# A change to a kernel

A Trainium2 kernel in raw Bass. Each change is traced through the code before it is run; then its result is given, and at the end why.

## The inputs

From the reference program:

~~~python
D_MODEL = 1024
BATCH = 1
SEQ = 256
DEPTH = 1
DEC_BATCH = 1
DEC_SEQ = 32
PAST_LEN = 512
CHUNK = 64
MIX_WIDTH = D_MODEL
GLA_HEADS = 4
GLA_VALUE_WIDTH = MIX_WIDTH // 2
GLA_KEY_WIDTH = GLA_VALUE_WIDTH // 2
GLA_HEAD_K = GLA_KEY_WIDTH // GLA_HEADS
GLA_HEAD_V = GLA_VALUE_WIDTH // GLA_HEADS
GLA_LOW_RANK = 16
GLA_GATE_NORMALIZER = 16.0
FOX_WIDTH = MIX_WIDTH - GLA_VALUE_WIDTH
FOX_HEAD_DIM = 64
FOX_HEADS = FOX_WIDTH // FOX_HEAD_DIM
FOX_Q_BLOCK = 128
IN_WIDTH = 2 * GLA_KEY_WIDTH + 2 * GLA_VALUE_WIDTH + GLA_LOW_RANK + 3 * FOX_WIDTH + FOX_HEADS
N_EXPERTS = 64
N_GROUPS = 8
TOPK_GROUPS = 4
TOP_K = 8
D_EXPERT = 256
D_SHARED = 256
ROUTED_SCALE = 2.5
EXPERT_BLOCK = 256
NORM_EPS = 1e-6
kernel_name = 'gla_fox_moe_adaln_stream_step'
_drawn_inputs = setup_inputs
def setup_inputs(seed: int = 0) -> dict:
    key = jax.random.key(seed)
    ks = jax.random.split(key, 32)
    def nrm(k, shape, s):
        return jax.random.normal(k, shape, jnp.float32) * s
    nl, d = DEPTH, D_MODEL
    return {
        'x_prompt': nrm(ks[0], (BATCH, SEQ, d), 1.0),
        'x_sample': nrm(ks[1], (DEC_BATCH, DEC_SEQ, d), 1.0),
        'state_gla': nrm(ks[2], (nl, DEC_BATCH, GLA_HEADS, GLA_HEAD_K, GLA_HEAD_V), 1.0),
        'cache_fox_k': nrm(ks[3], (nl, DEC_BATCH, PAST_LEN, FOX_HEADS, FOX_HEAD_DIM), 1.0),
        'cache_fox_v': nrm(ks[4], (nl, DEC_BATCH, PAST_LEN, FOX_HEADS, FOX_HEAD_DIM), 1.0),
        'cache_fox_logf': jax.nn.log_sigmoid(3.0 + nrm(ks[5], (nl, DEC_BATCH, PAST_LEN, FOX_HEADS), 1.0)),
        'c_prompt': nrm(ks[6], (BATCH, d), 1.0),
        'c_sample': nrm(ks[7], (DEC_BATCH, d), 1.0),
        'w_ada': nrm(ks[8], (nl, d, 6 * d), 0.5 * d ** -0.5),
        'b_ada': nrm(ks[9], (nl, 6 * d), 0.02),
        'g_norm_mix': 1.0 + nrm(ks[10], (nl, d), 0.05),
        'g_norm_ffn': 1.0 + nrm(ks[11], (nl, d), 0.05),
        'w_in': nrm(ks[12], (nl, d, IN_WIDTH), d ** -0.5),
        'w_gla_gk2': nrm(ks[13], (nl, GLA_LOW_RANK, GLA_KEY_WIDTH), GLA_LOW_RANK ** -0.5),
        'b_gla_gk': nrm(ks[14], (nl, GLA_KEY_WIDTH), 0.02),
        'g_gla_out': 1.0 + nrm(ks[15], (nl, GLA_HEAD_V), 0.05),
        'b_fox_f': jax.random.uniform(ks[16], (nl, FOX_HEADS), jnp.float32, 1.0, 5.0),
        'g_fox_out': 1.0 + nrm(ks[17], (nl, FOX_WIDTH), 0.05),
        'w_out': nrm(ks[18], (nl, MIX_WIDTH, d), MIX_WIDTH ** -0.5),
        'w_router': nrm(ks[19], (nl, d, N_EXPERTS), d ** -0.5),
        'b_router': nrm(ks[20], (nl, N_EXPERTS), 0.01),
        'w_exp_gate': nrm(ks[21], (nl, N_EXPERTS, d, D_EXPERT), d ** -0.5),
        'w_exp_up': nrm(ks[22], (nl, N_EXPERTS, d, D_EXPERT), d ** -0.5),
        'w_exp_down': nrm(ks[23], (nl, N_EXPERTS, D_EXPERT, d), D_EXPERT ** -0.5),
        'w_sh_gate': nrm(ks[24], (nl, d, D_SHARED), d ** -0.5),
        'w_sh_up': nrm(ks[25], (nl, d, D_SHARED), d ** -0.5),
        'w_sh_down': nrm(ks[26], (nl, D_SHARED, d), D_SHARED ** -0.5),
        'g_final': 1.0 + nrm(ks[27], (d,), 0.05),
    }
def setup_inputs(seed=0):
    import zlib
    import numpy as np
    out = dict(_drawn_inputs(seed))
    spreads = {}
    factors = {'cache_fox_logf': 2.96, 'b_gla_gk': 4.904, 'g_gla_out': 2.952, 'g_fox_out': 3.51}
    for name, (base, spread) in spreads.items():
        noise = np.random.default_rng([zlib.crc32(name.encode()), seed]).standard_normal(out[name].shape)
        drawn = base * np.exp(spread * noise) if base else spread * noise
        out[name] = jnp.asarray(drawn.astype(out[name].dtype))
    for name, factor in factors.items():
        out[name] = (out[name] * factor).astype(out[name].dtype)
    return out
~~~

## The kernel

This version passes the check below. Parts that the changes do not touch are left out, as marked.

~~~python
from contextlib import ExitStack
import concourse.bass as bass
from concourse import mybir
ALU = mybir.AluOpType
ACT = mybir.ActivationFunctionType
AX = mybir.AxisListType.X
F32 = mybir.dt.float32
BF16 = mybir.dt.bfloat16
F32R = mybir.dt.float32r
I32 = mybir.dt.int32
P = 128
D = 1024
KC = D // P
NP_, NS_ = 256, 32
N = NP_ + NS_
TN = [128, 128, 32]
T0 = [0, 128, 256]
# ... lines 18 to 21 left out
E, DE = 64, 256
# ... lines 23 to 26 left out
BLK = 64
CAP = 64
MAXB = -(-N // CAP)
PAIRS = E // 2
C_GQ, C_GK, C_GV, C_GG, C_LR, C_FQ, C_FK, C_FV, C_FF = 0, 256, 512, 1024, 1536, 1552, 2064, 2576, 3088
SLOT = 2048
def layer(nc, x_prompt, x_sample, state_gla, cache_fox_k, cache_fox_v, cache_fox_logf, c_prompt, c_sample,
# ... lines 34 to 37 left out
    place = {"at": nc.sbuf_base + (-nc.sbuf_base) % 64}
    def sb_at(name, shape, dt, at):
        return nc.alloc_sbuf_tensor_at(name, shape, dt, offset=at)
    def sb(name, shape, dt=F32):
# ... lines 42 to 44 left out
        at = place["at"]
        place["at"] = at + size + (-size) % 64
        return sb_at(name, shape, dt, at)
    ident = sb("ident", [P, P])
# ... lines 49 to 51 left out
    before = sb("before", [P, P])
# ... lines 53 to 69 left out
    w_rt = sb("w_rt", [P, KC, E])
# ... lines 71 to 76 left out
    base = place["at"]
    RING = base
    NSLOT = 12
    FRONT = 6
    ring = [sb_at(f"ring{i}", [P, SLOT], F32, RING + 8192 * i) for i in range(NSLOT)]
# ... lines 82 to 129 left out
    ada_row = sb("ada_row", [P, 512])
    assert place["at"] <= nc.sbuf_usable_end, (place["at"], nc.sbuf_usable_end)
    place["at"] = RING + 8192 * NSLOT
# ... lines 133 to 138 stand in the diff
    top = sb("top", [P, 3 * NG, 8])
    gs = sb("gs", [P, 3, NG])
    t8 = sb("t8", [P, 3, 8])
# ... lines 142 to 147 left out
    posm = sb("posm", [P, 3, E + 2])
    w_hl = sb("w_hl", [P, 3, 2, E + 2], F32R)
    iota = sb("iota", [P, MAXB * CAP])
    iota_i = sb("iota_i", [P, MAXB * CAP], I32)
    mcount = sb("mcount", [1, PAIRS])
    nx = sb("nx", [1, PAIRS])
    nxc = sb("nxc", [1, PAIRS])
    table = sb("table", [1, 2 * PAIRS + E + 2], I32)
    tie_i = sb("tie_i", [E, E + 1], I32)
    tie = sb("tie", [E, E + 1])
    e_col = sb("e_col", [E, 1])
    key = sb("key", [E, E + 1])
    rank = sb("rank", [E, 1])
    c_col = sb("c_col", [E, 1])
    onehot = sb("onehot", [E, E])
    h2hl = sb("h2hl", [P, 5, KC, P], F32R)
# ... lines 164 to 180 left out
    bank = [psum[:, 512 * i:512 * i + 512] for i in range(8)]
# ... lines 182 to 184 left out
        return ctx.enter_context(nc.semaphore(name))
    s = {n: sem(n) for n in (
        "x_in c_in small_in cache_in state_in consts zeros xT_ps xT_ok sq_ok ssq_ps rstd_ok rinv_ok xn_ok sc_ok gains_in row_zeros ada_row ada_T ada_ok "
# ... lines 188 to 195 stand in the diff
    wo = w_out[0].rearrange("(j p) n -> p j n", p=P)
    GROUPS = [C_GQ, C_GV, C_GG, C_FQ, C_FK, C_FV]
    pieces = []
    for k in range(KC):
        pieces.append((wa[:, k, 0:2048], 1))
    for c in GROUPS:
        pieces.append((wi[:, :, c:c + 512], 2))
# ... lines 203 to 207 left out
    at, slots_of, loads, owner, waits_of, turn = 0, [], [0] * NSLOT, {}, [], []
    for n, (_, w) in enumerate(pieces):
        assert w == 1 or at % 2 == 0
        sl = [(at + i) % FRONT for i in range(w)]
        at += w
        waits_of.append(max([owner[q] for q in sl if q in owner], default=-1))
        for q in sl:
            owner[q] = n
        slots_of.append(sl)
# ... lines 217 to 234 stand in the diff
        (g_mix[:, :], g_norm_mix[0].rearrange("(p k) -> p k", k=KC)),
        (g_ffn[:, :], g_norm_ffn[0].rearrange("(p k) -> p k", k=KC)),
        (g_fin[:, :], g_final.rearrange("(p k) -> p k", k=KC)),
# ... lines 238 to 269 left out
    def each_block(eng, b, body):
        further, first = pair_blocks(eng, b)
        with eng.If(further > 0):
            with eng.Fori(0, further) as j:
                body(eng.snap(first + j), j, False)
        body(eng.snap(first + further), further, True)
# ... lines 276 to 290 left out
    def _(sp):
        for i, (src, tn) in enumerate(((x_prompt[0, 0:128], 128), (x_prompt[0, 128:256], 128), (x_sample[0], 32))):
            sp.dma_start(x_tok[0:tn, i, :], src).then_inc(s["x_in"], 16)
        for n, (src, w) in enumerate(pieces):
            if waits_of[n] >= 0:
                m = waits_of[n]
                if FIRST_WIN <= m < FIRST_R1:
                    sp.wait_ge(s["wlo_ok"], 2 * (m - FIRST_WIN) + 2)
                else:
                    sp.wait_ge(s["w_used"], m + 1 if m < FIRST_WIN else m + 1 - len(GROUPS))
# ... lines 301 to 303 left out
            sp.dma_start(dst, src).then_inc(ring_in[slots_of[n][0]], 16)
        sp.wait_ge(s["x1_ok"], KC)
        sp.wait_ge(s["kv_out"], 96)
        sp.wait_ge(s["st_out"], 64)
        sp.wait_ge(s["f_out"], 32)
        for q, w, k in ((0, w_sh_gate, KC), (1, w_sh_up, KC), (2, w_sh_down, 2)):
            sp.dma_start(ring[SHARED + q][:, :], w[0].rearrange("(p k) n -> p (k n)", k=k)).then_inc(ring_in[SHARED + q], 16)
        GATE_UP, DOWN = ((0, w_exp_gate, KC), (1, w_exp_up, KC)), ((2, w_exp_down, 2),)
        def expert(u, e, parts):
            for q, w, k in parts:
# ... lines 314 to 320 stand in the diff
        sp.wait_ge(s["table_ok"], 1)
        with sp.Fori(1, PAIRS // 2) as it:
            for u in range(2):
                further, first = pair_blocks(sp, it * 2 + (u - 2))
                done = sp.snap(first + further + 1)
                ab = [expert_at(sp, it * 4 + (2 * u + x), E - 1) for x in range(2)]
                sp.wait_ge(s["pgu_ps"], done)
                for x in range(2):
                    expert(2 * u + x, ab[x], GATE_UP)
                sp.wait_ge(s["yd_ps"], done)
# ... lines 331 to 333 left out
    def _(act):
# ... lines 335 to 337 left out
        act.activation(scT[:, :, :].rearrange("p k g -> p g k"), cT[:, :, :], ACT.Silu).then_inc(s["sc_ok"], 1)
# ... lines 339 to 450 left out
        for k in range(KC):
            act.wait_ge(s["x1_ok"], k + 1)
            act.activation(sq1[:, k, :], xT[:, k, :], ACT.Square).then_inc(s["x2_sq"], 1)
        act.wait_ge(s["ssq_ps"], 2)
        act.activation(rstdB[:, :], bank[6][:, 0:N], ACT.Sqrt, bias=epst[:, 0:1], scale=1.0 / D).then_inc(s["rstd_ok"], 1)
        for k in range(KC):
            act.wait_ge(s["h2n_ok"], k + 1)
# ... lines 458 to 472 stand in the diff
            act.copy(acc[:, k, :], bank[5 + k % 2][:, 0:N]).then_inc(s["acc_ok"], 1)
        act.wait_ge(s["table_ok"], 1)
        def slots_in(n):
            for q in range(2):
                act.wait_ge(s["xs_ps"], num(act, n * 2 + (q + 1)))
                act.copy(xs[:, 4 * q:4 * q + 4, :], bank[q][:, :].rearrange("p (k n) -> p k n", k=4)).then_inc(s["xs_ok"], 1)
        def gathered(n):
            act.wait_ge(s["xg_ps"], num(act, n + 1))
# ... lines 481 to 487 stand in the diff
            act.wait_ge(s["hidT_ps"], num(act, n + 1))
            act.copy(hidT[:, :, :], bank[4][:, 0:2 * P].rearrange("p (j n) -> p j n", j=2)).then_inc(s["hidT_ok"], 1)
            gathered(n + 1)
            act.wait_ge(s["yd_ps"], num(act, n + 1))
            act.copy(yhi[:, :], psum[:, 4 * 512:6 * 512]).then_inc(s["yhi_ok"], 1)
        slots_in(0)
# ... lines 494 to 500 stand in the diff
            act.mul(acc[:, k, :], acc[:, k, :], g_fin[:, k:k + 1]).then_inc(s["y_scaled"], 1)
        act.wait_ge(s["ssqT_ps"], 1)
        for i in range(3):
            act.activation(rstdT[0:TN[i], i:i + 1], bank[6][0:TN[i], i:i + 1], ACT.Sqrt, bias=epst[0:TN[i], 0:1],
                           scale=1.0 / D).then_inc(s["rstdT_ok"], 1)
        for i in range(3):
            dst = y_sample[0] if i == 2 else y_prompt[0, 128 * i:128 * i + 128]
            act.wait_ge(s["rinv_ok"], i + 1)
            act.mul(y_half(yout, i, 0), bank[2 * i][0:TN[i], :].rearrange("t (k p) -> t k p", k=4),
                    rstdT[0:TN[i], i:i + 1]).then_inc(s["y_ok"], 1)
            act.wait_ge(s["y_ok"], i + 1)
            act.wait_ge(s["y_dve"], i + 1)
            act.dma_start(dst, yout[0:TN[i], i, :]).then_inc(s["out_done"], 16)
        act.wait_ge(s["out_done"], 48)
    @block.gpsimd
    def _(pool):
        z = s["zeros"]
        pool.memset(ident[:, :], 0.0).then_inc(z, 1)
# ... lines 519 to 524 left out
        for t in (ident, identb):
            pool.affine_select(out=t[:, :], in_=t[:, :], compare_op=ALU.not_equal, fill=1.0, base=0,
                               pattern=[[-1, P]], channel_multiplier=1).then_inc(z, 1)
        pool.affine_select(out=upper[:, :], in_=ones[:, :], compare_op=ALU.is_ge, fill=0.0, base=0,
                           pattern=[[1, P]], channel_multiplier=-1).then_inc(z, 1)
        pool.affine_select(out=lower[:, :], in_=ones[:, :], compare_op=ALU.is_gt, fill=0.0, base=0,
                           pattern=[[-1, P]], channel_multiplier=1).then_inc(z, 1)
        pool.wait_ge(z, 10)
        pool.affine_select(out=glamask[0:BLK, :], in_=ones[0:BLK, 0:BLK], compare_op=ALU.is_ge, fill=0.0, base=0,
                           pattern=[[1, BLK]], channel_multiplier=-1).then_inc(z, 1)
        pool.wait_ge(z, 11)
        pool.affine_select(out=before[:, :], in_=ones[:, :], compare_op=ALU.is_gt, fill=0.0, base=0,
                           pattern=[[1, P]], channel_multiplier=-1).then_inc(z, 1)
        pool.wait_ge(z, 12)
        pool.affine_select(out=glamask[BLK:P, :], in_=ones[BLK:P, 0:BLK], compare_op=ALU.is_ge, fill=0.0, base=0,
                           pattern=[[1, BLK]], channel_multiplier=-1).then_inc(z, 1)
        pool.wait_ge(z, 13)
        pool.affine_select(out=causal[:, :], in_=causal[:, :], compare_op=ALU.is_ge, fill=NEG, base=0,
                           pattern=[[-1, P]], channel_multiplier=1).then_inc(s["consts"], 1)
# ... lines 544 to 571 left out
        for q, (kp, ks_) in enumerate(((k_prompt, k_sample), (v_prompt, v_sample))):
            for i in range(2):
                pool.dma_start(kp[0, 0, 128 * i:128 * i + 128].rearrange("t h d -> t (h d)"), toks[:, 2 + q, i, :]).then_inc(s["kv_out"], 16)
            pool.dma_start(ks_[0, 0].rearrange("t h d -> t (h d)"), toks[0:NS_, 2 + q, 2, :]).then_inc(s["kv_out"], 16)
        pool.wait_ge(s["x1_ok"], KC)
# ... lines 577 to 580 left out
        last.then_inc(s["rt_zeros"], 1)
        pool.wait_ge(s["rt_zeros"], 1)
        for w in (NG, E):
            last = pool.memset(restart[w][:, ::w], 0.0)
        last.then_inc(s["rt_zeros"], 1)
        pool.wait_ge(s["rt_zeros"], 2)
# ... lines 587 to 594 stand in the diff
        pool.iota(tie_i[:, 0:1], pattern=[[0, 1]], base=0, channel_multiplier=1).then_inc(s["rt_zeros"], 1)
        pool.wait_ge(s["rt_zeros"], 6)
        pool.tensor_copy(e_col[:, :], tie_i[:, 0:1]).then_inc(s["rt_zeros"], 1)
        pool.wait_ge(s["rt_zeros"], 7)
        pool.iota(iota_i[:, :], pattern=[[1, MAXB * CAP]], base=0, channel_multiplier=0).then_inc(s["iota_ok"], 1)
        pool.wait_ge(s["iota_ok"], 1)
        pool.tensor_copy(iota[:, :], iota_i[:, :]).then_inc(s["iota_ok"], 1)
        pool.wait_ge(s["iota_ok"], 2)
        pool.memset(posm[:, :, :], -1.0).then_inc(s["iota_ok"], 1)
        pool.wait_ge(s["iota_ok"], 3)
        pool.memset(w_hl[:, :, :, :].bitcast(F32), 0.0).then_inc(s["iota_ok"], 1)
        pool.wait_ge(s["iota_ok"], 4)
        pool.wait_ge(s["x2_sq"], KC)
        pool.wait_ge(s["ssq_ps"], 2)
        pool.memset(h2hl[:, 4, :, :].bitcast(F32), 0.0).then_inc(s["iota_ok"], 1)
# ... lines 610 to 612 left out
    def _(pe):
        mm, tr = nc.tensor.matmul, nc.tensor.transpose
# ... lines 615 to 715 left out
        pe.wait_ge(s["cK_act"], 4)
        pe.wait_ge(s["cK_dve"], 4)
        ada_T(1, 3)
        def blocks():
            for b in range(5):
                i, pb, n = b // 2, 64 * (b % 2), BLK if b < 4 else NS_
                yield b, i, pb, n
        for b, i, pb, n in blocks():
            for h in range(GH):
                r, c = 64 * (h % 2), h // 2
                t0 = T0[i] + pb
                o = P * i + BLK * c
# ... lines 728 to 735 stand in the diff
                r, c = 64 * (h % 2), h // 2
                last = mm(update(b, c)[r:r + GK, :], kl_tok[pb:pb + n, i, GK * h:GK * h + GK],
                          toks[pb:pb + n, 0, i, GV * h:GV * h + GV], start=True, stop=True)
# ... lines 739 to 742 left out
        for b, i, pb, n in blocks():
# ... lines 744 to 820 left out
        def sumsq1(k):
            pe.wait_ge(s["x2_sq"], k + 1)
            return mm(bank[6][:, 0:N], ones[:, :], sq1[:, k, :], start=k == 0, stop=k == KC - 1)
        for k in range(KC):
            if k >= 4:
                pe.wait_ge(s["x1_ok"], k - 3)
            for j in range(8):
                w = piece(FIRST_WO + j // 4)[:, :].rearrange("p (j n) -> p j n", j=4)[:, j % 4, k::KC]
                last = mm(bank[k % 4][:, 0:N], w, mT[:, j, :], start=j == 0, stop=j == 7)
# ... lines 830 to 854 stand in the diff
                wait_dn(k)
                for j in range(2):
                    last = mm(bank[5 + k % 2][:, 0:N], wt[:, j, k::KC], actT[:, j, :], start=j == 0, stop=j == 1)
# ... lines 858 to 875 stand in the diff
                mm(pb[0:n, E * i:E * i + E], ones[:, 0:n], ch[:, j, :], start=j == 0, stop=False)
            mm(pb[0:n, E * i:E * i + E], before[0:n, 0:n], ch[0:n, i, :], start=i == 0, stop=True)
        for i in range(3):
            mm(pb[0:E, 3 * E:4 * E], ones[0:TN[i], 0:E], ch[0:TN[i], i, :], start=i == 0, stop=i == 2)
# ... lines 880 to 888 stand in the diff
        pe.wait_ge(s["acc_ok"], KC)
        pe.wait_ge(s["iota_ok"], 5)
        pe.wait_ge(s["table_ok"], 1)
        def gather(n, q):
            pe.wait_ge(s["sel_ok"], num(pe, n + 1))
            for t in range(5):
                last = mm(bank[q][:, :], sel[:, t // 2, :, :], h2hl[:, t, 4 * q:4 * q + 4, :], start=t == 0, stop=t == 4)
            last.then_inc(s["xs_ps"], 1)
        def gather_T(n, q):
            pe.wait_ge(s["xs_ok"], num(pe, n * 2 + (q + 1)))
            for k in range(4):
                last = tr(bank[q][:, P * k:P * k + P], xs[:, 4 * q + k, :], ident[:, :])
            if q:
                last.then_inc(s["xg_ps"], 1)
        def combine(n, k):
# ... lines 904 to 910 stand in the diff
            for i in range(3):
                last = mm(bank[2][:, 3 * P:3 * P + 4], sel[:, i, :, :], wp[:, i, :, :], start=i == 0, stop=i == 2)
            last.then_inc(s["slots_ps"], 1)
            for q in range(6):
                pe.wait_ge(ring_in[6 * u + q], num(pe, b * 8 + (16 + 16 * loads[6 * u + q] - 8 * u)))
            pe.wait_ge(s["xg_ok"], num(pe, n + 1))
            for k in range(KC):
                for x in range(2):
                    last = mm(bank[3][CAP * x:CAP * x + CAP, :].rearrange("p (g n) -> p g n", g=2), xg[:, k, CAP * x:CAP * x + CAP],
                              expert_w[2 * u + x][:, 0:2, DE * k:DE * k + DE], start=k == 0, stop=k == KC - 1,
                              tile_position=(0, CAP * x))
            last.then_inc(s["pgu_ps"], 1)
            gather(n + 1, 0)
            pe.wait_ge(s["ylo_ok"], num(pe, n + 1))
            combine(n, 0)
            gather(n + 1, 1)
            combine(n, 1)
            pe.wait_ge(s["hid_ok"], num(pe, n + 1))
            for i in range(2):
                last = tr(bank[4][:, P * i:P * i + P], hid[:, i::2], ident[:, :])
            last.then_inc(s["hidT_ps"], 1)
            combine(n, 2)
            gather_T(n + 1, 0)
            combine(n, 3)
            gather_T(n + 1, 1)
            combine(n, 4)
            combine(n, 5)
            pe.wait_ge(s["hidT_ok"], num(pe, n + 1))
            for half in range(2):
                for i in range(2):
                    for x in range(2):
                        o = D * i + 512 * half
                        last = mm(bank[4 + half][CAP * x:CAP * x + CAP, :], hidT[:, i, CAP * x:CAP * x + CAP],
                                  expert_w[2 * u + x][:, 2, o:o + 512], start=i == 0, stop=i == 1, tile_position=(0, CAP * x))
                if half == 0:
                    combine(n, 6)
                    combine(n, 7)
            last.then_inc(s["yd_ps"], 1)
        for q in range(2):
            gather(0, q)
        for q in range(2):
# ... lines 952 to 965 stand in the diff
        for k in range(KC):
            combine(n, k)
            if k >= LAG:
# ... lines 969 to 971 left out
        pe.wait_ge(s["fin_ok"], KC)
        pe.wait_ge(s["x2_sq"], 2 * KC)
# ... lines 974 to 977 left out
        last.then_inc(s["ssqT_ps"], 1)
    @block.vector
    def _(dve):
        chain = [0]
        def link(ins):
            chain[0] += 1
            ins.then_inc(s["d_chain"], 1)
            dve.wait_ge(s["d_chain"], chain[0])
# ... lines 986 to 1072 left out
            dve.tensor_copy(kS[0:FD, 2 * c, :], bank[c][0:FD, :]).then_inc(s["cK_dve"], 1)
# ... lines 1074 to 1172 left out
        for i in range(3):
            n = TN[i]
            dve.tensor_scalar(o_tok[0:n, i, 512:1024], o_tok[0:n, i, 512:1024], rs5[0:n, i, 4:5], None, ALU.mult).then_inc(s["on_ok"], 1)
        for j in range(1, 8, 2):
            dve.wait_ge(s["mT_ps"], j + 1)
            dve.tensor_scalar(mT[:, j, :], bank[j % 4][:, 0:N], g_gla[:, 0:1] if j < 4 else g_fox[:, j - 4:j - 3], None,
                              ALU.mult).then_inc(s["mT_dve"], 1)
        for k in range(KC):
            dve.wait_ge(s["mix_ps"], k + 1)
            dve.scalar_tensor_tensor(out=xT[:, k, 0:NP_], in0=bank[k % 4][:, 0:NP_], scalar=adaT[:, 2, 0, k:k + 1],
                                     in1=xT[:, k, 0:NP_], op0=ALU.mult, op1=ALU.add)
            dve.scalar_tensor_tensor(out=xT[:, k, NP_:N], in0=bank[k % 4][:, NP_:N], scalar=adaT[:, 2, 1, k:k + 1],
                                     in1=xT[:, k, NP_:N], op0=ALU.mult, op1=ALU.add).then_inc(s["x1_ok"], 1)
        dve.wait_ge(s["rstd_ok"], 2)
        link(dve.reciprocal(rstdB[:, :], rstdB[:, :]))
        dve.wait_ge(s["x1_ok"], KC)
        dve.wait_ge(s["gain_ok"], 4)
        for k in range(KC + 1):
            if k < KC:
                dve.tensor_tensor(h2T[:, k, :], xT[:, k, :], rstdB[:, :], ALU.mult).then_inc(s["h2n_ok"], 1)
            if k:
# ... lines 1194 to 1199 stand in the diff
            dve.tensor_tensor(a, vals, thr, ALU.is_gt)
            link(dve.tensor_tensor(b, vals, thr, ALU.is_equal))
            dve.tensor_reduce(r_n[:, :], a, AX, ALU.add)
            link(dve.tensor_tensor_scan(r_c[:, 0:3 * width], restart[width][:, :], r_b[:, 0:3 * width], 0.0, ALU.mult, ALU.add))
# ... lines 1204 to 1210 stand in the diff
                last = dve.max(top[:, NG * i + g, :], ch[:, i, 8 * g:8 * g + 8])
        link(last)
        link(dve.tensor_tensor(gs[:, :, :], top[:, :, 0].rearrange("p (i g) -> p i g", i=3), top[:, :, 1].rearrange("p (i g) -> p i g", i=3), ALU.add))
# ... lines 1214 to 1224 left out
        link(dve.tensor_tensor(wrt[:, :, :], sc[:, :, :], ch[:, :, :], ALU.mult))
        link(dve.tensor_reduce(r_n[:, :], wrt[:, :, :], AX, ALU.add))
        link(dve.tensor_scalar(r_n[:, :], r_n[:, :], 1e-20, None, ALU.add))
# ... lines 1228 to 1255 stand in the diff
        for n, i in halves:
            last = dve.tensor_scalar(posm[0:n, i, 0:E], posm[0:n, i, 0:E], 1.0, None, ALU.subtract)
        link(last)
        for n, i in halves:
# ... lines 1260 to 1268 stand in the diff
        link(dve.tensor_copy(table[:, 0:PAIRS], nx[:, :]))
        link(dve.tensor_tensor_scan(nxc[:, :], ones[0:1, 0:PAIRS], nx[:, :], 0.0, ALU.mult, ALU.add))
        link(dve.tensor_tensor(nxc[:, :], nxc[:, :], nx[:, :], ALU.subtract))
        dve.tensor_tensor(table[:, PAIRS:2 * PAIRS], nxc[:, :], iota[0:1, 0:PAIRS], ALU.add).then_inc(s["table_ok"], 1)
        dve.wait_ge(s["table_ok"], 1)
        def select_slots(b, at):
            for x in range(2):
                e = expert_at(dve, b * 2 + x, E + 1)
                dve.tensor_tensor(sel[:, :, x, :], iota[:, bass.ds(at, CAP)].unsqueeze(1).broadcast_to([P, 3, CAP]),
                                  posm[:, :, bass.ds(e, 1)].broadcast_to([P, 3, CAP]), ALU.is_equal)
                last = dve.tensor_copy(wp[:, :, :, x:x + 1], w_hl[:, :, :, bass.ds(e, 1)].bitcast(F32))
            last.then_inc(s["sel_ok"], 1)
        def add(n, k):
            dve.wait_ge(s["comb_ps"], num(dve, n * KC + (k + 1)))
            dve.wait_ge(s["acc_ok"], num(dve, n * KC + (k + 1)))
            dve.tensor_tensor(acc[:, k, :], bank[6 + k % 2][:, 0:N], acc[:, k, :], ALU.add).then_inc(s["acc_ok"], 1)
        def dve_block(n, b, j, last_of_pair):
            dve.wait_ge(s["slots_ps"], num(dve, n + 1))
            for x in range(2):
                last = dve.tensor_reduce(ws[CAP * x:CAP * x + CAP, :], bank[2][CAP * x:CAP * x + CAP, 3 * P + x:3 * P + 4:2], AX, ALU.add)
            last.then_inc(s["ws_ok"], 1)
# ... lines 1290 to 1293 left out
            dve.wait_ge(s["sl_ok"], num(dve, n + 1))
            dve.wait_ge(s["ws_ok"], num(dve, n + 1))
            dve.scalar_tensor_tensor(out=hid[:, :], in0=bank[3][:, DE:2 * DE], scalar=ws[:, 0:1], in1=silg[:, :],
                                     op0=ALU.mult, op1=ALU.mult).then_inc(s["hid_ok"], 1)
            for k in range(KC):
                add(n, k)
# ... lines 1300 to 1309 stand in the diff
        n = total_blocks(dve)
        def finish(k):
            dve.wait_ge(s["acc_ok"], num(dve, n * KC + (KC + k + 1)))
            dve.scalar_tensor_tensor(out=acc[:, k, 0:NP_], in0=acc[:, k, 0:NP_], scalar=adaT[:, 5, 0, k:k + 1],
                                     in1=xT[:, k, 0:NP_], op0=ALU.mult, op1=ALU.add)
            dve.scalar_tensor_tensor(out=acc[:, k, NP_:N], in0=acc[:, k, NP_:N], scalar=adaT[:, 5, 1, k:k + 1],
                                     in1=xT[:, k, NP_:N], op0=ALU.mult, op1=ALU.add).then_inc(s["fin_ok"], 1)
# ... lines 1317 to 1321 left out
        for i in range(3):
            dve.wait_ge(s["rstdT_ok"], i + 1)
            dve.reciprocal(rstdT[0:TN[i], i:i + 1], rstdT[0:TN[i], i:i + 1]).then_inc(s["rinv_ok"], 1)
        for i in range(3):
            dve.wait_ge(s["rinv_ok"], i + 1)
            dve.tensor_scalar(y_half(yout, i, 1), bank[2 * i + 1][0:TN[i], :].rearrange("t (k p) -> t k p", k=4),
                              rstdT[0:TN[i], i:i + 1], None, ALU.mult).then_inc(s["y_dve"], 1)
# ... lines 1329 to 1350 left out
~~~

## The check

Each version is built for the chip and then run in the instruction-level simulator with its race detector on. The run must end, and the outputs must be finite and agree with the reference within bounds. A version can fail by a data race, a semaphore race, a deadlock, NaN or inf, wrong values, a read of memory that it has not written, or a refusal by the build. The simulator fills memory that was never written with NaN and refuses most reads of bytes that still belong to an earlier tile. The race detector takes semaphore waits and drains, with what follows from them, as order. Queue order serves between TensorE's matmuls and transposes, except in the row-tile case below; on another engine it does not order a compute instruction's write after an earlier compute instruction's read, whatever the distance. It also counts as data races, when nothing orders them, two engines on one PSUM bank and 32-partition quadrant, reads included; two matmuls from different row tiles of one tiling mode into one bank and quadrant; and two Pool instructions in which different Q7 cores both read or both write the same 16 partitions, the cores being counted from each operand's start partition. A wait on an engine's compute instruction covers its earlier compute instructions. Most reads of SBUF or PSUM bytes last written under another tensor's name are refused, padding included.

## Change 1, to the kernel above

~~~diff
--- before.py
+++ after.py
@@ -133,6 +133,7 @@
     acc = sb("acc", [P, KC, N])
     h2T = sb("h2T", [P, KC, N])
     actT = sb("actT", [P, 2, N])
+    scoreT = sb_at("scoreT", [E, N], F32, place["at"])
     sil = sb("sil", [P, 2, N])
     sc = sb("sc", [P, 3, E])
     ch = sb("ch", [P, 3, E])
@@ -188,8 +189,8 @@
         "gain_ok hhi_act hhi_dve hT_act hT_dve hlo_ok whi_ok wlo_ok lf_zero lr_ps z_ps z_act z_dve narrow_ps glr_ok ff_ok lf_abs lf_ln logf_ok f_out crow_ps crow_ok crow_out rows_in ones_ok "
         "tok_ps tok_act tok_dve kv_out cK_ps cK_act cK_dve gate_ps gate_x gate_abs gate_ln cum_ok gexp_ok gprod_ok klT_ps klT_ok aT_ps aT_ok "
         "upd_ps state_ok st_out go_ps go_ok sc_ps max_ok exp_ok pT_ps pT_ok po_ps po_ok ssq_act rs_act on_ok mT_ps mT_act mT_dve "
-        "mix_ps x1_ok d_chain a_chain w_used x2_sq h2n_ok h2_ok h2s_ok rt_ps rt_sc wrt_ok gu_ps sil_ok act_ok "
-        "dn_ps acc_ok h2t_ps h2hi_ok h2lo_ok pos_ps rank_ok order_ps table_ok iota_ok rt_zeros sel_ok slots_ps ws_ok comb_ok xs_ps xs_ok xg_ps xg_ok pgu_ps sl_ok hid_ok hidT_ps hidT_ok yd_ps yhi_ok ylo_ok comb_ps fin_ok y_scaled ssqT_ps rstdT_ok y_ps y_ok y_dve out_done").split()}
+        "mix_ps x1_ok d_chain a_chain w_used x2_sq h2n_ok h2_ok h2s_ok rt_ps rt_sc rtT_ps wrt_ok gu_ps sil_ok act_ok "
+        "dn_ps acc_ok h2t_ps h2hi_ok h2lo_ok pos_ps rank_ok order_ps table_ok iota_ok rt_zeros sel_ok slots_ps ws_ok comb_ok xs_ps xs_ok xg_ps xg_ok pgu_ps sl_ok hid_ok hidT_ps hidT_ok yd_ps yhi_ok ylo_ok comb_ps fin_ok y_scaled ssqT_ps rstdT_ok y_ok y_dve out_done").split()}
     ring_in = [sem(f"ring_in{i}") for i in range(NSLOT)]
     wa = w_ada[0].rearrange("(p k) n -> p k n", k=KC)
     wi = w_in[0].rearrange("(p k) n -> p k n", k=KC)
@@ -217,18 +218,16 @@
         loads[sl[0]] += 1
         turn.append(loads[sl[0]])
     FIRST_WIN, FIRST_R1, FIRST_WO = KC, KC + 6, KC + 6 + 2 * KC
-    NPIECE = len(pieces)
     def half_group(g):
         return pair[slots_of[FIRST_WIN + g // 2][0] // 2][:, :].rearrange("p (k n) -> p k n", k=KC)[:, :, 256 * (g % 2):256 * (g % 2) + 256]
     def piece_in(eng, n):
         eng.wait_ge(ring_in[slots_of[n][0]], 16 * turn[n])
     def piece(n):
         return ring[slots_of[n][0]] if pieces[n][1] == 1 else pair[slots_of[n][0] // 2]
-    SHARED = 6
-    loads[SHARED] += 1
-    loads[SHARED + 1] += 1
-    loads[SHARED + 2] += 1
-    PER = 4
+    SHARED = FRONT
+    for q in range(3):
+        loads[SHARED + q] += 1
+    EARLY = 4
     FIRST_KEY = (N + 1) * E
     block = ctx.enter_context(nc.Block())
     small = [
@@ -314,7 +313,7 @@
                 src = w[0].rearrange("e (p k) n -> e p (k n)", k=k)[bass.ds(e, 1)].rearrange("e p n -> (e p) n")
                 sp.dma_start(expert_w[u][:, q, :], src).then_inc(ring_in[3 * u + q], 16)
         for u in range(4):
-            sp.wait_ge(s["w_used"], NPIECE - len(GROUPS))
+            sp.wait_ge(s["mix_ps"], KC)
             if u == 2:
                 sp.wait_ge(s["dn_ps"], KC)
             expert(u, u, GATE_UP + DOWN)
@@ -458,15 +457,16 @@
             act.activation(h2T[:, k, 0:NP_], h2T[:, k, 0:NP_], ACT.Identity, bias=adaT[:, 3, 0, k:k + 1],
                            scale=gain2[:, 0, k:k + 1]).then_inc(s["h2_ok"], 1)
         act.wait_ge(s["rt_ps"], 1)
-        act.wait_ge(s["rt_zeros"], 2)
-        for i in range(3):
-            act.activation(sc[0:TN[i], i, :], bank[5][0:TN[i], E * i:E * i + E], ACT.Sigmoid).then_inc(s["rt_sc"], 1)
-        act.wait_ge(s["gu_ps"], 1)
-        for j in range(2):
-            act.activation(sil[:, j, :], bank[j][:, 0:N], ACT.Silu).then_inc(s["sil_ok"], 1)
+        act.activation(scoreT[:, :], bank[5][0:E, 0:N], ACT.Sigmoid).then_inc(s["rt_sc"], 1)
         for q in range(6):
             i = q // 2
+            if q == 4:
+                act.wait_ge(s["gu_ps"], 3)
+                for j in range(2):
+                    act.activation(sil[:, j, :], bank[j][:, 0:N], ACT.Silu).then_inc(s["sil_ok"], 1)
             act.wait_ge(s["h2t_ps"], q + 1)
+            if q == 4:
+                act.wait_ge(s["iota_ok"], 5)
             act.copy(h2hl[0:TN[i], 2 * i, 4 * (q % 2):4 * (q % 2) + 4, :], bank[4 + q % 2][0:TN[i], :].rearrange("t (k p) -> t k p", k=4)).then_inc(s["h2hi_ok"], 1)
         for k in range(KC):
             act.wait_ge(s["dn_ps"], k + 1)
@@ -481,7 +481,7 @@
             for q in range(2):
                 last = act.copy(xg[:, 4 * q:4 * q + 4, :], bank[q][:, :].rearrange("p (k n) -> p k n", k=4))
             last.then_inc(s["xg_ok"], 1)
-        def act_block(n, j, last):
+        def act_block(n):
             act.wait_ge(s["pgu_ps"], num(act, n + 1))
             act.activation(silg[:, :], bank[3][:, 0:DE], ACT.Silu).then_inc(s["sl_ok"], 1)
             slots_in(n + 1)
@@ -494,7 +494,7 @@
         gathered(0)
         with act.Fori(0, PAIRS // 2) as it:
             for u in range(2):
-                each_block(act, it * 2 + u, act_block)
+                each_block(act, it * 2 + u, lambda n, j, last: act_block(n))
         for k in range(KC):
             act.wait_ge(s["fin_ok"], k + 1)
             act.activation(sq2[:, k, :], acc[:, k, :], ACT.Square).then_inc(s["x2_sq"], 1)
@@ -587,8 +587,8 @@
         pool.iota(tie_i[:, 0:E], pattern=[[-1, E]], base=E - 1, channel_multiplier=0)
         pool.iota(tie_i[:, E:E + 1], pattern=[[0, 1]], base=E - 1, channel_multiplier=-1).then_inc(s["rt_zeros"], 1)
         pool.wait_ge(s["rt_zeros"], 3)
-        pool.iota(tie_i[:, 0:PER], pattern=[[-FIRST_KEY, PER]], base=PER * FIRST_KEY, channel_multiplier=0)
-        pool.iota(tie_i[0:PER, E:E + 1], pattern=[[0, 1]], base=PER * FIRST_KEY, channel_multiplier=-FIRST_KEY).then_inc(s["rt_zeros"], 1)
+        pool.iota(tie_i[:, 0:EARLY], pattern=[[-FIRST_KEY, EARLY]], base=EARLY * FIRST_KEY, channel_multiplier=0)
+        pool.iota(tie_i[0:EARLY, E:E + 1], pattern=[[0, 1]], base=EARLY * FIRST_KEY, channel_multiplier=-FIRST_KEY).then_inc(s["rt_zeros"], 1)
         pool.wait_ge(s["rt_zeros"], 4)
         pool.tensor_copy(tie[:, :], tie_i[:, :]).then_inc(s["rt_zeros"], 1)
         pool.wait_ge(s["rt_zeros"], 5)
@@ -728,8 +728,6 @@
                 last = mm(bank[6 + h % 2][pb:pb + n, o:o + n], ke[r:r + GK, c, t0:t0 + n], qe[r:r + GK, c, t0:t0 + n],
                           start=True, stop=True)
         last.then_inc(s["aT_ps"], 1)
-        pe.wait_ge(s["cK_act"], 4)
-        pe.wait_ge(s["cK_dve"], 4)
         pe.wait_ge(s["klT_ok"], 1)
         for b, i, pb, n in blocks():
             for h in range(GH):
@@ -830,25 +828,13 @@
             last.then_inc(s["mix_ps"], 1)
             if k >= 2:
                 sumsq1(k - 2)
-        pe.wait_ge(s["mix_ps"], KC)
-        for _ in range(2):
-            mm(bank[7][0:2, 0:2], ident[:, 0:2], ident[:, 0:2], start=True, stop=True).then_inc(s["w_used"], 1)
         sumsq1(KC - 2)
         sumsq1(KC - 1).then_inc(s["ssq_ps"], 1)
         for k in range(KC):
             pe.wait_ge(s["h2_ok"], k + 1)
             pe.wait_ge(s["h2s_ok"], k + 1)
-            for i in (0, 2, 1):
-                last = mm(bank[5][0:TN[i], E * i:E * i + E], h2T[:, k, T0[i]:T0[i] + TN[i]], w_rt[:, k, :],
-                          start=k == 0 and i == 0, stop=k == KC - 1 and i == 1)
+            last = mm(bank[5][0:E, 0:N], w_rt[:, k, :], h2T[:, k, :], start=k == 0, stop=k == KC - 1)
         last.then_inc(s["rt_ps"], 1)
-        def gate_up(q0):
-            for j in range(2):
-                for w in range(2):
-                    wt = ring[q0 + w][:, :].rearrange("p (k n) -> p k n", k=KC)
-                    for k in range(KC):
-                        last = mm(bank[j + 2 * w][:, 0:N], wt[:, k, j::2], h2T[:, k, :], start=k == 0, stop=k == KC - 1)
-            last.then_inc(s["gu_ps"], 1)
         def down(q0, wait_dn):
             wt = ring[q0 + 2][:, :].rearrange("p (j n) -> p j n", j=2)
             for k in range(KC):
@@ -858,18 +844,31 @@
                 last.then_inc(s["dn_ps"], 1)
         for q in range(3):
             pe.wait_ge(ring_in[SHARED + q], 16)
-        gate_up(SHARED)
-        pe.wait_ge(s["rt_sc"], 3)
-        for q in range(6):
-            i = q // 2
-            if q >= 2:
-                pe.wait_ge(s["h2lo_ok"], q - 1)
-            for k in range(4):
-                last = tr(bank[4 + q % 2][0:TN[i], P * k:P * k + P], h2T[:, 4 * (q % 2) + k, T0[i]:T0[i] + TN[i]], ident[:, :])
-            last.then_inc(s["h2t_ps"], 1)
-        pe.wait_ge(s["h2lo_ok"], 6)
+        def shared_gate_up(j, w):
+            wt = ring[SHARED + w][:, :].rearrange("p (k n) -> p k n", k=KC)
+            for k in range(KC):
+                last = mm(bank[j + 2 * w][:, 0:N], wt[:, k, j::2], h2T[:, k, :], start=k == 0, stop=k == KC - 1)
+            last.then_inc(s["gu_ps"], 1)
+        def h2_tokens(i):
+            for q in (2 * i, 2 * i + 1):
+                if q >= 2:
+                    pe.wait_ge(s["h2lo_ok"], q - 1)
+                for k in range(4):
+                    last = tr(bank[4 + q % 2][0:TN[i], P * k:P * k + P], h2T[:, 4 * (q % 2) + k, T0[i]:T0[i] + TN[i]], ident[:, :])
+                last.then_inc(s["h2t_ps"], 1)
+        shared_gate_up(0, 0)
+        pe.wait_ge(s["rt_sc"], 1)
+        for i in range(3):
+            last = tr(bank[7][0:TN[i], E * i:E * i + E], scoreT[:, T0[i]:T0[i] + TN[i]], ident[0:E, 0:E])
+        last.then_inc(s["rtT_ps"], 1)
+        h2_tokens(0)
+        shared_gate_up(0, 1)
+        shared_gate_up(1, 0)
+        h2_tokens(1)
+        shared_gate_up(1, 1)
+        h2_tokens(2)
         pe.wait_ge(s["wrt_ok"], 1)
-        pb = bank[4]
+        pb = bank[7]
         for i in range(3):
             n = TN[i]
             for j in range(i):
@@ -880,9 +879,10 @@
         for i in range(3):
             last = mm(pb[0:E, 4 * E:4 * E + 1], ch[0:TN[i], i, :], ones[0:TN[i], 0:1], start=i == 0, stop=i == 2)
         last.then_inc(s["pos_ps"], 1)
+        pe.wait_ge(s["h2lo_ok"], 6)
         pe.wait_ge(s["rank_ok"], 1)
-        mm(bank[7][0:1, 0:E], e_col[:, :], onehot[:, :], start=True, stop=True)
-        mm(bank[7][0:1, E:2 * E], c_col[:, :], onehot[:, :], start=True, stop=True).then_inc(s["order_ps"], 1)
+        mm(bank[4][0:1, 0:E], e_col[:, :], onehot[:, :], start=True, stop=True)
+        mm(bank[4][0:1, E:2 * E], c_col[:, :], onehot[:, :], start=True, stop=True).then_inc(s["order_ps"], 1)
         pe.wait_ge(s["act_ok"], 2)
         pe.wait_ge(s["rstd_ok"], 2)
         down(SHARED, lambda k: pe.wait_ge(s["acc_ok"], k - 1) if k >= 2 else None)
@@ -904,7 +904,7 @@
             pe.wait_ge(s["acc_ok"], num(pe, n * KC + (KC + k - 1)))
             mm(bank[6 + k % 2][:, 0:N], yhi[:, k::KC], comb[:, :], start=True, stop=False)
             mm(bank[6 + k % 2][:, 0:N], ylo[:, k::KC], comb[:, :], start=False, stop=True).then_inc(s["comb_ps"], 1)
-        def pe_block(u, n, b, j, last_of_pair):
+        def pe_block(u, n, b):
             pe.wait_ge(s["comb_ok"], num(pe, n + 1))
             for i in range(3):
                 tr(bank[2][:, P * i:P * i + P], sel[:, i, :, :].bitcast(F32), ident[:, :])
@@ -952,14 +952,13 @@
             gather_T(0, q)
         with pe.Fori(0, PAIRS // 2) as it:
             for u in range(2):
-                each_block(pe, it * 2 + u, lambda n, j, last: pe_block(u, n, it * 2 + u, j, last))
+                each_block(pe, it * 2 + u, lambda n, j, last: pe_block(u, n, it * 2 + u))
         n = total_blocks(pe)
         pe.wait_ge(s["ylo_ok"], num(pe, n + 1))
         def y_T(k):
             pe.wait_ge(s["y_scaled"], k + 1)
             for i in range(3):
-                last = tr(bank[2 * i + k // 4][0:TN[i], P * (k % 4):P * (k % 4) + P], acc[:, k, T0[i]:T0[i] + TN[i]], ident[:, :])
-            last.then_inc(s["y_ps"], 1)
+                tr(bank[2 * i + k // 4][0:TN[i], P * (k % 4):P * (k % 4) + P], acc[:, k, T0[i]:T0[i] + TN[i]], ident[:, :])
         pe.wait_ge(s["xg_ok"], num(pe, n + 1))
         pe.wait_ge(s["comb_ok"], num(pe, n + 1))
         LAG = 4
@@ -1194,6 +1193,14 @@
                 dve.wait_ge(s["h2n_ok"], k)
                 dve.tensor_scalar(h2T[:, k - 1, NP_:N], h2T[:, k - 1, NP_:N], gain2[:, 1, k - 1:k], adaT[:, 3, 1, k - 1:k],
                                   ALU.mult, ALU.add).then_inc(s["h2s_ok"], 1)
+        def low_part(q):
+            i, k = q // 2, 4 * (q % 2)
+            if q == 4:
+                dve.wait_ge(s["iota_ok"], 5)
+            dve.wait_ge(s["h2hi_ok"], q + 1)
+            low = h2hl[NS_:2 * NS_, 4, k:k + 4, :] if i == 2 else h2hl[:, 2 * i + 1, k:k + 4, :]
+            dve.tensor_tensor(low, bank[4 + q % 2][0:TN[i], :].rearrange("t (k p) -> t k p", k=4),
+                              h2hl[0:TN[i], 2 * i, k:k + 4, :].bitcast(F32), ALU.subtract).then_inc(s["h2lo_ok"], 1)
         def select(out, vals, width, k):
             thr = t8[:, :, k - 1:k].broadcast_to([P, 3, width])
             a, b, c = (t[:, 0:3 * width].rearrange("p (i e) -> p i e", i=3) for t in (r_a, r_b, r_c))
@@ -1204,7 +1211,12 @@
             link(dve.tensor_tensor(c, c, r_n[:, :].unsqueeze(2).broadcast_to([P, 3, width]), ALU.add))
             link(dve.scalar_tensor_tensor(out=c, in0=c, scalar=float(k), in1=b, op0=ALU.is_le, op1=ALU.mult))
             link(dve.tensor_tensor(out, a, c, ALU.add))
-        dve.wait_ge(s["rt_sc"], 3)
+        dve.wait_ge(s["rtT_ps"], 1)
+        dve.wait_ge(s["rt_zeros"], 2)
+        dve.tensor_copy(sc[:, 0:2, :], bank[7][:, 0:2 * E].rearrange("p (i e) -> p i e", i=2))
+        link(dve.tensor_copy(sc[0:NS_, 2, :], bank[7][0:NS_, 2 * E:3 * E]))
+        for q in range(2):
+            low_part(q)
         link(dve.tensor_tensor(ch[:, :, :], sc[:, :, :], b_rt[:, :].unsqueeze(1).broadcast_to([P, 3, E]), ALU.add))
         for i in range(3):
             for g in range(NG):
@@ -1228,28 +1240,25 @@
         link(dve.reciprocal(r_n[:, :], r_n[:, :]))
         dve.scalar_tensor_tensor(out=wrt[:, :, :], in0=wrt[:, :, :], scalar=RSCALE, in1=r_n[:, :].unsqueeze(2).broadcast_to([P, 3, E]),
                                  op0=ALU.mult, op1=ALU.mult).then_inc(s["wrt_ok"], 1)
-        for j in range(2):
-            dve.wait_ge(s["sil_ok"], j + 1)
-            dve.tensor_tensor(actT[:, j, :], bank[2 + j][:, 0:N], sil[:, j, :], ALU.mult).then_inc(s["act_ok"], 1)
-        dve.wait_ge(s["iota_ok"], 5)
-        for q in range(6):
-            i, k = q // 2, 4 * (q % 2)
-            dve.wait_ge(s["h2hi_ok"], q + 1)
-            low = h2hl[NS_:2 * NS_, 4, k:k + 4, :] if i == 2 else h2hl[:, 2 * i + 1, k:k + 4, :]
-            dve.tensor_tensor(low, bank[4 + q % 2][0:TN[i], :].rearrange("t (k p) -> t k p", k=4),
-                              h2hl[0:TN[i], 2 * i, k:k + 4, :].bitcast(F32), ALU.subtract).then_inc(s["h2lo_ok"], 1)
+        for q in range(2, 6):
+            if q == 4:
+                for j in range(2):
+                    dve.wait_ge(s["sil_ok"], j + 1)
+                    dve.wait_ge(s["gu_ps"], 4)
+                    dve.tensor_tensor(actT[:, j, :], bank[2 + j][:, 0:N], sil[:, j, :], ALU.mult).then_inc(s["act_ok"], 1)
+            low_part(q)
         dve.wait_ge(s["iota_ok"], 5)
         dve.wait_ge(s["pos_ps"], 1)
         dve.wait_ge(s["rt_zeros"], 7)
-        dve.scalar_tensor_tensor(out=key[:, 0:E], in0=bank[4][0:E, 3 * E:4 * E], scalar=float(E), in1=tie[:, 0:E], op0=ALU.mult, op1=ALU.add)
-        link(dve.scalar_tensor_tensor(out=key[:, E:E + 1], in0=bank[4][0:E, 4 * E:4 * E + 1], scalar=float(E), in1=tie[:, E:E + 1],
+        dve.scalar_tensor_tensor(out=key[:, 0:E], in0=bank[7][0:E, 3 * E:4 * E], scalar=float(E), in1=tie[:, 0:E], op0=ALU.mult, op1=ALU.add)
+        link(dve.scalar_tensor_tensor(out=key[:, E:E + 1], in0=bank[7][0:E, 4 * E:4 * E + 1], scalar=float(E), in1=tie[:, E:E + 1],
                                       op0=ALU.mult, op1=ALU.add))
-        dve.tensor_copy(c_col[:, :], bank[4][0:E, 4 * E:4 * E + 1])
+        dve.tensor_copy(c_col[:, :], bank[7][0:E, 4 * E:4 * E + 1])
         link(dve.tensor_scalar(onehot[:, :], key[:, 0:E], key[:, E:E + 1], 0.0, ALU.is_gt, ALU.add, accum_out=rank[:, :]))
         dve.tensor_scalar(onehot[:, :], iota[0:E, 0:E], rank[:, :], None, ALU.is_equal).then_inc(s["rank_ok"], 1)
         halves = ((P, slice(0, 2)), (NS_, slice(2, 3)))
         for n, i in halves:
-            last = dve.scalar_tensor_tensor(out=posm[0:n, i, 0:E], in0=bank[4][0:n, 0:3 * E].rearrange("p (i e) -> p i e", i=3)[:, i, :],
+            last = dve.scalar_tensor_tensor(out=posm[0:n, i, 0:E], in0=bank[7][0:n, 0:3 * E].rearrange("p (i e) -> p i e", i=3)[:, i, :],
                                             scalar=1.0, in1=ch[0:n, i, :], op0=ALU.add, op1=ALU.mult)
             dve.tensor_copy(w_hl[0:n, i, 0, 0:E], wrt[0:n, i, :])
         link(last)
@@ -1260,9 +1269,9 @@
             dve.tensor_tensor(w_hl[0:n, i, 1, 0:E], wrt[0:n, i, :], w_hl[0:n, i, 0, 0:E].bitcast(F32), ALU.subtract)
         link(dve.tensor_copy(posm[NS_:2 * NS_, 2, 0:E], posm[0:NS_, 2, 0:E]))
         dve.wait_ge(s["order_ps"], 1)
-        dve.tensor_copy(table[:, 2 * PAIRS:2 * PAIRS + E], bank[7][0:1, 0:E])
+        dve.tensor_copy(table[:, 2 * PAIRS:2 * PAIRS + E], bank[4][0:1, 0:E])
         dve.tensor_copy(table[:, 2 * PAIRS + E:], iota[0:1, E:E + 2])
-        link(dve.tensor_reduce(mcount[:, :], bank[7][0:1, E:2 * E].rearrange("o (g m) -> o g m", m=2), AX, ALU.max))
+        link(dve.tensor_reduce(mcount[:, :], bank[4][0:1, E:2 * E].rearrange("o (g m) -> o g m", m=2), AX, ALU.max))
         link(dve.tensor_scalar(nx[:, :], mcount[:, :], float(CAP), None, ALU.is_gt))
         for j in range(2, MAXB):
             link(dve.scalar_tensor_tensor(out=nx[:, :], in0=mcount[:, :], scalar=float(CAP * j), in1=nx[:, :], op0=ALU.is_gt, op1=ALU.add))
@@ -1300,10 +1309,10 @@
             dve.tensor_copy(comb[:, :], bank[2][:, 0:N]).then_inc(s["comb_ok"], 1)
             dve.wait_ge(s["yhi_ok"], num(dve, n + 1))
             dve.tensor_tensor(ylo[:, :], psum[:, 4 * 512:6 * 512], yhi[:, :].bitcast(F32), ALU.subtract).then_inc(s["ylo_ok"], 1)
+        select_slots(0, 0)
         dve.memset(comb[:, :].bitcast(F32), 0.0).then_inc(s["comb_ok"], 1)
         dve.memset(yhi[:, :].bitcast(F32), 0.0)
         dve.memset(ylo[:, :].bitcast(F32), 0.0).then_inc(s["ylo_ok"], 1)
-        select_slots(0, 0)
         with dve.Fori(0, PAIRS // 2) as it:
             for u in range(2):
                 each_block(dve, it * 2 + u, lambda n, j, last: dve_block(n, it * 2 + u, j, last))
~~~

### Trace

1. The diff, hunk by hunk.
- `scoreT` [64, 288] fp32 is placed at the address `sil` takes next, so the two names alias.
- Semaphores: `rtT_ps` added, `y_ps` removed.
- `NPIECE` removed; `SHARED = FRONT` (6); `PER` becomes `EARLY` (4).
- SP: expert loads wait `mix_ps >= 8` instead of `w_used`.
- ACT: one Sigmoid from `bank[5]` into `scoreT`; the Silu pair moves to q == 4 behind `gu_ps >= 3`; `iota_ok >= 5` added.
- `act_block` and `pe_block` lose unused arguments; Pool rename only.
- PE: second `cK_act`/`cK_dve` waits removed.
- PE: the `mix_ps` self-wait and two dummy matmuls on `bank[7]` removed; router now writes `bank[5][0:64, 0:288]`.
- PE: gate/up split in four (`gu_ps` 1..4), score transposes into `bank[7]`, `pb` moves from bank 4 to 7, `h2lo_ok >= 6` moves later.
- PE: order matmuls move from bank 7 to 4.
- DVE: `low_part`, copies of `bank[7]` into `sc`, reads of banks 4 and 7 swapped, `select_slots(0, 0)` moved before the memsets.

2. Removed waits and increments. The `cK` waits repeat two identical waits just before `ada_T(1, 3)`, so they add nothing. No printed line waits on `y_ps`. The `w_used` waits of the piece loop concern earlier owners only, never the last two pieces, so the two lost increments are not needed there. `mix_ps >= 8` fires on the last mix matmul, the last reader of the `w_out` pieces, and covers earlier PE work; SP has also waited `x1_ok >= 8` already.

3. Alias `scoreT`/`sil`. `scoreT` takes 1152 bytes on partitions 0..63, the bytes of `sil[:, 0, :]`. ACT writes `scoreT` after `rt_ps >= 1`; PE reads it after `rt_sc >= 1`. Can the Silu overwrite it early? `gu_ps` counts (0,0)=1, (0,1)=2, (1,0)=3, (1,1)=4. Value 3 comes from a matmul after the transposes, so `act.wait_ge(s["gu_ps"], 3)` covers them, and through `rt_sc` the Sigmoid write. Silu reads banks 0 and 1, written at counts 1 and 3. DVE reads `sil` only after Silu wrote all 128 partitions under that name.

4. Router and `bank[5]`. lhsT `w_rt[:, k, :]` is [128, 64], rhs [128, 288], 288 ≤ 512 columns, one group with `start` at k == 0. `h2_tokens(0)` writes bank 5 at q = 1, after `pe.wait_ge(s["rt_sc"], 1)`, so the Sigmoid read has ended.

5. `bank[7]` with score transposes. Input is [64, TN], output [TN, 64], identity `ident[0:64, 0:64]`; nothing accumulates. Earlier readers of bank 7 lie in left-out lines; the old dummy write there stood earlier in PE's stream than the new one. These 64-row transposes share bank 7 with no other row tile near them: all three start at partition 0. DVE copies after `rtT_ps >= 1`. PE next writes `pb` after `wrt_ok >= 1`, a later DVE instruction, which covers both copies. `sc[32:, 2, :]` is not written by the copies; the `rt_zeros >= 2` wait moves with the write to DVE, and the memsets behind it are left out.

6. Banks 4/5 and `h2hl`, trip by trip. q = 0: PE `h2t_ps` 1, ACT copies bank 4 (`h2hi_ok` 1), DVE `low_part(0)` gives `h2lo_ok` 1. q = 1: same on bank 5. q = 2 and 3 wait `h2lo_ok` 1 and 2, given before the routing chain. q = 4 and 5 wait 3 and 4. ACT and DVE never meet on a bank: DVE waits `h2hi_ok >= q + 1`, and ACT's next read of that bank needs `h2t_ps >= q + 3`, which needs `h2lo_ok >= q + 1`.

7. Do the early ACT and DVE writes to `h2hl` at q = 0..3 need `iota_ok >= 5`? Pool's memset touches only `h2hl[:, 4]`, written at q = 4, 5; ACT and DVE both wait 5 at q == 4. The memset's own waits (`x2_sq >= 8`, `ssq_ps >= 2`) suggest that earlier tensors used by ACT and PE share those bytes. For slices 0..3, ACT's wait on `h2t_ps` comes from PE instructions after `sumsq1`, covering PE's earlier reads there, and DVE follows through `h2hi_ok`. `low_part(4)` takes `in0` from PSUM, so only one SBUF input exists.

8. Deadlock? DVE: `rtT_ps`, `low_part(0)`, `low_part(1)`, chain, `wrt_ok`, `low_part(2)` needs `h2hi_ok` 3, so `h2t_ps` 3, so `h2lo_ok` 1: given. `low_part(3)` likewise. At q == 4 DVE needs `sil_ok` (ACT done with q = 3, `gu_ps` 3) and `gu_ps` 4; `shared_gate_up(1, 1)` follows `h2_tokens(1)`, needing only `h2lo_ok` 2. `h2_tokens(2)` needs 3 and 4, already given. PE then passes `wrt_ok`, raises `pos_ps`, waits `h2lo_ok >= 6`, which DVE gives before its own `pos_ps` wait. The chain has no cycle.

9. Banks 2 and 3. DVE reads bank 2 (count 2) and bank 3 (count 4) after `gu_ps >= 4`. The first writes follow `h2s_ok` waits, covering DVE's mix reads of banks 0..3. Reuse of banks 0..2 comes after `act_ok >= 2`, which follows `sil_ok` 2.

10. Order matmuls into `bank[4]`. They follow `h2lo_ok >= 6` and `rank_ok`, so q = 4 readers are done. DVE reads after `order_ps >= 1`; PE's next write to bank 4 follows `table_ok`. `down` uses banks 5 and 6, bank 5 being released by `h2lo_ok` 6. DVE's `posm` reads of bank 7 now run with no PE write there until `combine`, behind `table_ok`.

11. `select_slots(0, 0)` before the memsets. It sits directly after `dve.wait_ge(s["table_ok"], 1)`, a wait on DVE's own instruction covering `posm`, `w_hl` and `table`. New question: the memsets of `comb`, `yhi`, `ylo` now follow `sel_ok` 1 rather than precede it. PE reads those three only after `comb_ok >= n + 1` and `ylo_ok >= n + 1`; the latter covers the `yhi` memset. ACT rewrites `yhi` after `yd_ps`, which follows those waits. Whether `sel` or `wp` alias these buffers lies in left-out allocations.

12. ACT no longer waits `rt_zeros`. Its writes to `scoreT`/`sil` lie above the ring, and follow `x1_ok >= 8` and `rt_ps`, the same point at which Pool and the old Silu began reusing that region or later than it.

13. Weighing. No printed line leaves a race, a cycle or an unwritten read. The riskiest new access is the Silu write over `scoreT` after PE's transposes, closed by `act.wait_ge(s["gu_ps"], 3)`; next is the first bank 7 write, whose earlier readers are left out. The forecast is a pass.

Verdict before the run: it passes the check (chance of passing: 80 in 100).

### Result

The version passed the check.

## Why change 1 passed

A near version failed with a data race:

~~~text
RaceCondition: Single-core race (core 0)
WRITE(h2hl_174) without proper synchronization with prior op WRITE(h2hl_174) which is Pool instruction #58, but this WRITE is only synchronized with Pool instructions through #46.
Prior Instruction I-1143 :  PL Memset wait:S[ssq_ps]>=2 out=[dt.float32@h2hl_174_set+4096:[[5120, 128], [1, 1024]]] mode=Const constant=0  update:S[iota_ok]++1
Current Instruction I-790 : ACT TensorCopy wait:S[h2t_ps]>=5 out=[dt.float32r@h2hl_174_set+4096:[[5120, 32], [1, 512]]] in=[dt.float32@psum_set+2048:[[4096, 32], [1, 512]]]  update:S[h2hi_ok]++1
~~~

From that version to this one (the hunks that bear on the fault; 13 others are left out):

~~~diff
--- before.py
+++ after.py
@@ -468,4 +466,6 @@
                     act.activation(sil[:, j, :], bank[j][:, 0:N], ACT.Silu).then_inc(s["sil_ok"], 1)
             act.wait_ge(s["h2t_ps"], q + 1)
+            if q == 4:
+                act.wait_ge(s["iota_ok"], 5)
             act.copy(h2hl[0:TN[i], 2 * i, 4 * (q % 2):4 * (q % 2) + 4, :], bank[4 + q % 2][0:TN[i], :].rearrange("t (k p) -> t k p", k=4)).then_inc(s["h2hi_ok"], 1)
         for k in range(KC):
~~~

The weakest place is `h2hl[:, 4, :, :]`, which Pool zeroes with the memset that raises `iota_ok` to 5 and which ACT overwrites on partitions 0..31 at q = 4 and 5. The message names that pair: I-1143 (Pool Memset) and I-790 (ACT TensorCopy behind `h2t_ps>=5`, so q = 4), both at offset 4096 = 4 × 8 × 128. The rule comes from the check: two engines writing the same bytes need a semaphore wait, or a chain of waits, between them.

In the original kernel the same copy had no `iota_ok` wait and was covered by a chain. DVE waited `iota_ok >= 5` before all six subtractions, PE's transposes at q = 4 waited `h2lo_ok >= 3`, and ACT waited `h2t_ps >= 5`. With `low_part` waiting only `if q == 4`, as in this change and likely in the near version, `h2lo_ok` 3 comes from q = 2 and no longer follows the memset.

The near version lacks `if q == 4: act.wait_ge(s["iota_ok"], 5)`; this version has it before the copy. The wait also holds for q = 5, which ACT issues later. On a chip a late memset would zero the high part of the 32 sample tokens (not run). The simulator pass settles nothing about the chip.

The trace in hindsight. Step 7 decided it: it found that the memset touches slice 4 alone and that ACT and DVE both wait `iota_ok >= 5` at q == 4, the wait the near version lacks. It did not note the lost chain through `h2lo_ok`.

Step 12 holds for Pool's wait on `x1_ok >= 8`, a point earlier than `rt_ps`. It is false in "the same point … or later than it" for the old Silu, which waited `gu_ps >= 1`, later than the `scoreT` write at `rt_ps`.

Steps 2 (piece list), 5 (earlier bank 7 readers, `sc` memsets), 7 (alias guessed), 11 and 12 rested on left-out lines. The pass settles those doubts for the simulator only.

To carry over. When a semaphore wait on one engine is moved later or narrowed to some trips, list the accesses on other engines that were ordered only through a chain passing that wait, and check that each now has its own wait or a chain that still holds.
